# A change to a kernel

A Trainium2 kernel in raw Bass. Each change is traced through the code before it is run; then its result is given, and at the end why.

## The inputs

From the reference program:

~~~python
D_MODEL = 1024
BATCH = 1
SEQ = 512
DEPTH = 2
CHUNK = 64
SUB = 8
EPS = 1e-6
D_FF = 4 * D_MODEL
HALF_MIX = D_MODEL // 2
HG_DK = 128
HG_HEADS = HALF_MIX // 128
HG_DV = HALF_MIX // HG_HEADS
HG_KD = HG_HEADS * HG_DK
HG_VD = HG_HEADS * HG_DV
GLA_HEADS = HALF_MIX // 128
GLA_DV = HALF_MIX // GLA_HEADS
GLA_DK = GLA_DV // 2
GLA_KD = GLA_HEADS * GLA_DK
GLA_VD = GLA_HEADS * GLA_DV
GLA_GATE_RANK = 16
GLA_GATE_TEMP = 16.0
EVEN_SPLITS = (HG_KD, HG_KD, HG_VD, HG_VD, GLA_KD, GLA_KD, GLA_VD, GLA_VD, GLA_GATE_RANK)
EVEN_IN = 2 * HG_KD + 2 * HG_VD + 2 * GLA_KD + 2 * GLA_VD + GLA_GATE_RANK
EVEN_MIX = HG_VD + GLA_VD
MLA_HEADS = D_MODEL // 128
MLA_Q_RANK = 3 * D_MODEL // 8
MLA_KV_RANK = D_MODEL // 4
MLA_NOPE = 128
MLA_ROPE = 64
MLA_V = 128
ODD_SPLITS = (MLA_Q_RANK, MLA_KV_RANK, MLA_ROPE)
ODD_IN = MLA_Q_RANK + MLA_KV_RANK + MLA_ROPE
ROPE_THETA = 10000.0
Q_BLOCK = 128
MAX_POS_OFFSET = 8192
N_EVEN = (DEPTH + 1) // 2
N_ODD = DEPTH // 2
def setup_inputs(seed: int = 0) -> dict:
    key = jax.random.key(seed)
    ks = jax.random.split(key, 18)
    f32 = jnp.float32
    def dense(k, shape):
        return jax.random.normal(k, shape, f32) * shape[-2] ** -0.5
    def gain(k, shape):
        return 1.0 + 0.02 * jax.random.normal(k, shape, f32)
    x = jax.random.normal(ks[0], (BATCH, SEQ, D_MODEL), f32)
    offset = jax.random.randint(ks[1], (BATCH, 1), 0, MAX_POS_OFFSET, dtype=jnp.int32)
    positions = offset + jnp.arange(SEQ, dtype=jnp.int32)[None, :]
    return {
        'x': x,
        'positions': positions,
        'norm_gains': gain(ks[2], (DEPTH, 4, D_MODEL)),
        'ev_w_in': dense(ks[3], (N_EVEN, D_MODEL, EVEN_IN)),
        'hg_lb_table': 0.5 * jax.random.normal(ks[4], (N_EVEN + 1, HG_KD), f32),
        'gla_w_gate': dense(ks[5], (N_EVEN, GLA_GATE_RANK, GLA_KD)),
        'gla_b_gate': 0.1 * jax.random.normal(ks[6], (N_EVEN, GLA_KD), f32),
        'hg_out_norm': gain(ks[7], (N_EVEN, HG_DV)),
        'gla_out_norm': gain(ks[8], (N_EVEN, GLA_DV)),
        'ev_w_out': dense(ks[9], (N_EVEN, EVEN_MIX, D_MODEL)),
        'od_w_in': dense(ks[10], (N_ODD, D_MODEL, ODD_IN)),
        'mla_q_norm': gain(ks[11], (N_ODD, MLA_Q_RANK)),
        'mla_w_uq': dense(ks[12], (N_ODD, MLA_Q_RANK, MLA_HEADS * (MLA_NOPE + MLA_ROPE))),
        'mla_kv_norm': gain(ks[13], (N_ODD, MLA_KV_RANK)),
        'mla_w_ukv': dense(ks[14], (N_ODD, MLA_KV_RANK, MLA_HEADS * (MLA_NOPE + MLA_V))),
        'od_w_out': dense(ks[15], (N_ODD, MLA_HEADS * MLA_V, D_MODEL)),
        'mlp_w1': dense(ks[16], (DEPTH, D_MODEL, D_FF)),
        'mlp_w2': dense(ks[17], (DEPTH, D_FF, D_MODEL)),
    }
def setup_inputs(seed=0):
    import zlib
    import numpy as np
    out = dict(_drawn_inputs(seed))
    spreads = {}
    factors = {'hg_out_norm': 5.228, 'gla_out_norm': 5.345, 'mla_q_norm': 8.0, 'mla_kv_norm': 4.675}
    for name, (base, spread) in spreads.items():
        noise = np.random.default_rng([zlib.crc32(name.encode()), seed]).standard_normal(out[name].shape)
        drawn = base * np.exp(spread * noise) if base else spread * noise
        out[name] = __import__('jax').numpy.asarray(drawn.astype(out[name].dtype))
    for name, factor in factors.items():
        out[name] = (out[name] * factor).astype(out[name].dtype)
    return out
~~~

## The kernel

This version passes the check below. Parts that the changes do not touch are left out, as marked.

~~~python
from contextlib import ExitStack
import concourse.bass as bass
from concourse import mybir
ALU = mybir.AluOpType
ACT = mybir.ActivationFunctionType
F32 = mybir.dt.float32
F32R = mybir.dt.float32r
I32 = mybir.dt.int32
AX_X = mybir.AxisListType.X
P = 128
T = 512
D = 1024
KD = D // P
NT = T // P
# ... lines 15 to 28 left out
V_LB, V_BG, V_HGN, V_GLN, V_QN, V_KVN, V_ROWS = 64, 72, 74, 75, 76, 79, 81
STAGE, SPLIT = 2, 4
# ... lines 31 to 33 left out
PI_IN = 3.1415925
def trunk(nc, x, positions, norm_gains, ev_w_in, hg_lb_table, gla_w_gate, gla_b_gate, hg_out_norm,
# ... lines 36 to 39 left out
    PACK_OF = [0, 0, 1, 1, 2, 3, 4, 5]
    FIRST = [0, 2, 4, 5, 6, 7]
    def gate_col(o):
        return GR + (HEAD[o] - 4) * P if HEAD[o] >= 4 else HG + HEAD[o] * P
    def key_tiles(p):
        kind, a = PACKS[p]
        if kind == "gla":
            return [(("k", p), GK + a * P), (("q", p), GQ + a * P), (("z", p), None)]
        return [(("f", p), HF + a * P), (("q", p), HQ + a * P)]
    def value_tiles(p):
        kind, a = PACKS[p]
        return [(("v", o), (GV + (HEAD[o] - 4) * P) if kind == "gla" else HI + a * P)
                for o in range(8) if PACK_OF[o] == p]
# ... lines 53 to 72 stand in the diff
    tile_of_unit = []
    tile_no = {}
    unit_no = {}
    def add_tile(name, unit=None):
        tile_no[name] = len(tile_no)
        if unit is not None:
            tile_of_unit[unit] = tile_no[name]
    def add_unit(name, loads):
        unit_no[name] = len(units)
        units.append(loads)
        tile_of_unit.append(None)
        return unit_no[name]
# ... lines 85 to 88 left out
    for tile, col, *_ in SLOTS:
        if tile is not None:
            add_tile(tile, None if col is None else add_unit(tile, [((KD, P), 0, P, rows(w, col, col + P))]))
# ... lines 92 to 107 left out
    for what, c0 in (("mv", NOPE), ("mk", 0)):
# ... lines 109 to 140 left out
    with ExitStack() as ctx:
        def sb(name, shape, dt=F32, scope=ctx):
            return scope.enter_context(nc.sbuf_tensor(name, shape, dt))
        def sem(name):
            return ctx.enter_context(nc.semaphore(name))
        xT = sb("xT", [P, KD, T])
        h_hi = sb("h_hi", [P, KD, T], F32R)
        h_lo = sb("h_lo", [P, KD, T], F32R)
# ... lines 149 to 154 left out
        ident = sb("ident", [P, P])
# ... lines 156 to 158 left out
        vec = sb("vec", [P, V_ROWS])
# ... lines 160 to 162 left out
        sq = sb("sq", [P, 2, T])
        tmp = sb("tmp", [P, 2, T])
        rinv = sb("rinv", [P, 2, T])
# ... lines 166 to 168 left out
        with ExitStack() as s2:
            vbuf = sb("vbuf", [P, 4, T], F32, s2)
# ... lines 171 to 179 left out
            ke_t = sb("ke_t", [P, NT - 1, P], F32, s2)
# ... lines 181 to 203 left out
        bank = [ctx.enter_context(nc.psum_tensor(f"bank{b}", [P, T], F32)) for b in range(2)]
        pp = [ctx.enter_context(nc.psum_tensor(f"pp{b}", [P, LEVELS + 1, P], F32)) for b in range(2)]
        po = ctx.enter_context(nc.psum_tensor("po", [P, T], F32))
        misc = ctx.enter_context(nc.psum_tensor("misc", [P, T], F32))
        s_bank = [pp[0][:, 0:4, :], pp[0][:, 4:8, :], pp[1][:, 0:4, :]]
        s_bank = [v.rearrange("p a b -> p (a b)") for v in s_bank]
        t_bank = [pp[1][:, 4:8, :], misc[:, :].rearrange("p (a b) -> p a b", a=4)]
        x_in = [sem(f"x_in{i}") for i in range(4)]
        vec_in, consts_ready, vec_done = sem("vec_in"), sem("consts_ready"), sem("vec_done")
        vec_ready, pos_in, out_stored = sem("vec_ready"), sem("pos_in"), sem("out_stored")
        stage_in = [sem(f"stage_in{s}") for s in range(STAGE)]
        hi_ready, lo_ready = sem("hi_ready"), sem("lo_ready")
        tile_done = sem("tile_done")
        act_chain, dve_chain, pool_chain = sem("act_chain"), sem("dve_chain"), sem("pool_chain")
        x_ready = sem("x_ready")
        y_ready = {j: sem(f"y_ready{j}") for j in (1, 3, 5, 7)}
        sq_ready = [sem(f"sq_ready{j}") for j in range(9)]
        sq_used = [sem(f"sq_used{j}") for j in range(9)]
        r_ready = [sem(f"r_ready{j}") for j in range(9)]
        h_f32, h_high, h_ready = sem("h_f32"), sem("h_high"), sem("h_ready")
        f_sig, f_gate, f_log, b_ready = sem("f_sig"), sem("f_gate"), sem("f_log"), sem("b_ready")
        g_sig, gate_ready, q_ready, k_ready = sem("g_sig"), sem("gate_ready"), sem("q_ready"), sem("k_ready")
        v_ready, ga_ready, d_ready, e_ready = sem("v_ready"), sem("ga_ready"), sem("d_ready"), sem("e_ready")
        xl_ready, ket_done, ket_ready = sem("xl_ready"), sem("ket_done"), sem("ket_ready")
        kv_done, state_ready, p_done, p_read = sem("kv_done"), sem("state_ready"), sem("p_done"), sem("p_read")
        a_ready, o_done, o_sq, o_sum = sem("a_ready"), sem("o_done"), sem("o_sq"), sem("o_sum")
        o_rinv, o_read, mix_f32, mix_high, mix_ready = (sem("o_rinv"), sem("o_read"), sem("mix_f32"),
                                                        sem("mix_high"), sem("mix_ready"))
        c_ready, rope_ready, vt_ready, kt_ready = sem("c_ready"), sem("rope_ready"), sem("vt_ready"), sem("kt_ready")
        sin_arg, sin_ready, qn_ready, qr_ready = sem("sin_arg"), sem("sin_ready"), sem("qn_ready"), sem("qr_ready")
        s_done, nmax_ready, prob_exp, prob_ready = sem("s_done"), sem("nmax_ready"), sem("prob_exp"), sem("prob_ready")
        pt_done, pt_ready, pv_done, att_high, att_ready = (sem("pt_done"), sem("pt_ready"), sem("pv_done"),
                                                           sem("att_high"), sem("att_ready"))
        relu_ready = [sem(f"relu_ready{l}") for l in range(2)]
        hid_f32 = [sem(f"hid_f32_{l}") for l in range(2)]
        hid_high = [sem(f"hid_high{l}") for l in range(2)]
# ... lines 240 to 245 stand in the diff
        def says(name, s, value):
            read[tile_no[name]] = (s, value)
        for k in range(KD):
            says(("x", k), x_ready, k + 1)
            says(("eo", k), y_ready[1], k + 1)
            says(("oo", k), y_ready[5], k + 1)
# ... lines 252 to 256 left out
            if k < 7:
                says(("oi", k), c_ready if k < 5 else kr_read, k + 1 if k < 5 else k - 4)
            says(("mv", k // 4, k % 4), vt_ready, k + 1)
            says(("mk", k // 4, k % 4), kt_ready, k + 1)
            says(("qn", k // 2, k % 2), qn_ready, k + 1)
            says(("qr", k // 2, k % 2), rot_read, k + 1)
# ... lines 263 to 269 stand in the diff
            eng.wait_ge(*read[n])
        def wait_bank(eng, n, i=None):
            if i is None:
                if n >= 2:
                    wait_read(eng, n - 2)
            else:
                s, value = read[n - 2]
                eng.wait_ge(s, value + KD * (i - 1))
        def wait_tile(eng, n, i=0):
            eng.wait_ge(tile_done, n + 1 + 16 * i)
        def split_high(act, u, i=0):
# ... lines 281 to 283 left out
            if u >= SPLIT:
                act.wait_ge(tile_done, tile_of_unit[u - SPLIT] + 1 + 16 * i)
            n = unit_size(u)
            nc.scalar.copy(w_hi[:, u % SPLIT, 0:n], stage[:, u % STAGE, 0:n]).then_inc(hi_ready, 1)
        def split_low(dve, u, i=0):
# ... lines 289 to 292 left out
            nc.vector.tensor_tensor(w_lo[:, u % SPLIT, 0:n], stage[:, u % STAGE, 0:n],
                                    w_hi[:, u % SPLIT, 0:n].bitcast(F32), ALU.subtract).then_inc(lo_ready, 1)
        AHEAD_HI, AHEAD_LO = SPLIT, SPLIT - 1
        class Chain:
            def __init__(self, eng, s):
                self.eng, self.sem, self.n = eng, s, 0
            def link(self, ins, i=0, per=0):
                self.n += 1
                ins.then_inc(self.sem, 1)
                self.eng.wait_ge(self.sem, self.n + per * i)
# ... lines 303 to 309 left out
        def _(sp):
# ... lines 311 to 313 left out
            def stage_free(u, i=0):
                if u >= STAGE:
                    sp.wait_ge(hi_ready, u - STAGE + 1 + 16 * i)
                    sp.wait_ge(lo_ready, u - STAGE + 1 + 16 * i)
            def load(u):
                stage_free(u)
                for shape, c0, c1, src in units[u]:
                    size = shape[0] * shape[1]
                    slot = stage[:, u % STAGE, 0:size].rearrange("p (k c) -> p k c", k=shape[0])
# ... lines 323 to 354 left out
        def _(pool):
            nc.gpsimd.memset(ones[:, :], 1.0).then_inc(consts_ready, 1)
            nc.gpsimd.memset(eps[:, :], EPS).then_inc(consts_ready, 1)
            ch = Chain(pool, pool_chain)
# ... lines 359 to 396 left out
        def _(act):
            ch = Chain(act, act_chain)
# ... lines 399 to 408 left out
            def inv_rms(src, width, slot, ready):
                ch.link(nc.scalar.activation(rinv[:, slot, :], src, ACT.Ln, bias=eps[:, 0:1], scale=1.0 / width))
                nc.scalar.activation(rinv[:, slot, :], rinv[:, slot, :], ACT.Exp, scale=-0.5).then_inc(ready, 1)
            def pre_norm(j, xs, hs):
                for k in range(KD):
# ... lines 414 to 416 left out
                    nc.scalar.activation(sq[:, k % 2, :], xT[:, k, :], ACT.Square).then_inc(sq_ready[j], 1)
                act.wait_ge(sq_used[j], KD)
                inv_rms(misc[:, :], D, 0, r_ready[j])
                for k in range(KD):
                    act.wait_ge(h_f32, hs + k + 1)
                    nc.scalar.copy(h_hi[:, k, :], tmp[:, k % 2, :]).then_inc(h_high, 1)
            def y_square(j, ys, m):
# ... lines 424 to 426 left out
                nc.scalar.activation(sq[:, m % 2, :], y[:, m, :], ACT.Square).then_inc(sq_ready[j], 1)
# ... lines 428 to 440 left out
            nc.scalar.copy(ga_t[:, :], bank[n % 2][0:GATE_RANK, :]).then_inc(ga_ready, 1)
            pump(unit_no[("ga", 0)])
            def decay(p, lv):
# ... lines 444 to 452 left out
                elif lv == LEVELS:
                    nc.scalar.activation(d, d, ACT.Exp, scale=-s).then_inc(e_ready, 1)
                    if p >= 2:
                        act.wait_ge(state_ready, p - 1)
# ... lines 457 to 461 left out
            def evacuate(what, i):
                n = tile_no[(what, i)]
                ps = bank[n % 2][:, :]
                wait_tile(act, n)
                if what in ("q", "k") and i >= 3:
                    act.wait_ge(p_done, NT * FIRST[i - 2])
                if what == "f":
                    act.wait_ge(b_ready, i)
                    nc.scalar.activation(t_f[:, :], ps, ACT.Sigmoid).then_inc(f_sig, 1)
                elif what == "g":
# ... lines 472 to 474 left out
                    nc.scalar.activation(t_g[:, :], ps, ACT.Sigmoid).then_inc(g_sig, 1)
                elif what == "q":
                    scale = 1.0 if PACKS[i][0] == "hg" else GLA_DK ** -0.5
                    nc.scalar.activation(qs[i % 3], ps, ACT.Copy, scale=scale).then_inc(q_ready, 1)
                    if PACKS[i][0] == "hg":
                        act.wait_ge(f_gate, i + 1)
                        nc.scalar.activation(t_f[:, :], t_f[:, :], ACT.Ln).then_inc(f_log, 1)
                elif what == "k":
                    nc.scalar.activation(ks[i % 3], ps, ACT.Copy).then_inc(k_ready, 1)
# ... lines 484 to 489 stand in the diff
                        act.wait_ge(b_ready, i)
                    bg = vec[:, V_BG + i:V_BG + i + 1]
                    nc.scalar.activation(t_f[:, :], ps, ACT.Identity, bias=bg).then_inc(z_read, 1)
                    act.wait_ge(z_read, i + 1)
                    ch.link(nc.scalar.activation(t_g[:, :], t_f[:, :], ACT.Abs))
                    ch.link(nc.scalar.activation(t_g[:, :], t_g[:, :], ACT.Exp, scale=-1.0))
# ... lines 496 to 528 stand in the diff
                        y_square(j, 0, m - 1)
                    wait_tile(act, tile_no[(name, m)])
                    pump(unit_no[(name, m)])
                y_square(j, 0, KD - 1)
                post_norm(j)
            linear_out("eo", 1)
            pre_norm(2, KD, KD)
            def mlp(layer, j):
                n0, u0 = tile_no[("mlp", layer, 0, 0)], unit_no[("mlp", layer, 0, 0)]
                def group(i, last):
                    for m in range(2 * KD):
                        n = n0 + m
                        wait_tile(act, n, i)
                        if m < KD:
                            if m >= 2:
                                act.wait_ge(hid_f32[layer], m - 1 + KD * i)
                            nc.scalar.activation(sq[:, m % 2, :], bank[n % 2][:, :], ACT.Relu).then_inc(relu_ready[layer], 1)
                        if not last or m < 2 * KD - AHEAD_HI or layer == 0:
                            pump(u0 + m, i)
                        if m < KD:
                            act.wait_ge(hid_f32[layer], m + 1 + KD * i)
                            nc.scalar.copy(a_hi[:, m, :], tmp[:, m % 2, :]).then_inc(hid_high[layer], 1)
                        elif last and m > KD:
                            y_square(j, (GROUPS - 1) * KD, m - KD - 1)
                with act.Fori(0, GROUPS - 1) as i:
                    group(i, False)
                group(GROUPS - 1, True)
# ... lines 556 to 559 left out
            for m in range(5):
                n = tile_no[("oi", m)]
                wait_tile(act, n)
                nc.scalar.activation(y[:, m, :], bank[n % 2][:, :], ACT.Copy).then_inc(c_ready, 1)
# ... lines 564 to 566 left out
                nc.scalar.activation(sq[:, m % 2, :], y[:, m, :], ACT.Square).then_inc(sq_ready[8], 1)
# ... lines 568 to 574 left out
            for j, k in enumerate((3, 4, 0, 1, 2)):
                act.wait_ge(h_f32, 3 * KD + j + 1)
                nc.scalar.copy(h_hi[:, k, :], tmp[:, j % 2, :]).then_inc(h_high, 1)
# ... lines 578 to 580 left out
            for what in ("mv", "mk"):
                for g in range(2):
                    for j in range(4):
# ... lines 584 to 586 left out
                        nc.scalar.activation(dst, bank[n % 2][:, :], ACT.Copy).then_inc(
# ... lines 588 to 600 left out
            def att_out(h):
                act.wait_ge(pv_done, h + 1)
                nc.scalar.copy(a_hi[:, h, :], po[:, :]).then_inc(att_high, 1)
# ... lines 604 to 619 left out
        def _(dve):
            ch = Chain(dve, dve_chain)
            def pump(u, i=0):
                split_low(dve, u + AHEAD_LO, i)
            def pre_norm(j, layer, which, hs):
                dve.wait_ge(r_ready[j], 1)
                for k in range(KD + 1):
                    if 2 <= k < KD:
                        dve.wait_ge(h_ready, hs + k - 1)
                    if k < KD:
                        nc.vector.scalar_tensor_tensor(out=tmp[:, k % 2, :], in0=xT[:, k, :], scalar=gain(layer, which, k),
                                                       in1=rinv[:, 0, :], op0=ALU.mult, op1=ALU.mult).then_inc(h_f32, 1)
                    if k >= 1:
                        dve.wait_ge(h_high, hs + k)
                        nc.vector.tensor_tensor(h_lo[:, k - 1, :], tmp[:, (k - 1) % 2, :],
                                                h_hi[:, k - 1, :].bitcast(F32), ALU.subtract).then_inc(h_ready, 1)
# ... lines 636 to 643 left out
            nc.vector.tensor_copy(vec[:, :], misc[:, 0:V_ROWS]).then_inc(vec_ready, 1)
# ... lines 645 to 654 left out
            for k in range(KD):
                n = tile_no[("x", k)]
                wait_tile(dve, n)
                nc.vector.tensor_copy(xT[:, k, :], bank[n % 2][:, :]).then_inc(x_ready, 1)
# ... lines 659 to 663 left out
            def decayed(p, lv):
# ... lines 665 to 668 left out
                if lv < LEVELS:
                    L = 64 >> lv
                    nc.vector.tensor_tensor(halves(x_[:, lv, :], L)[:, :, 0, :], halves(k, L)[:, :, 0, :],
                                            halves(e, L)[:, :, 0, :], ALU.mult)
                    nc.vector.tensor_tensor(halves(x_[:, lv, :], L)[:, :, 1, :], halves(q, L)[:, :, 1, :],
                                            halves(e, L)[:, :, 1, :], ALU.mult).then_inc(xl_ready, 1)
                elif lv == LEVELS:
                    if p >= 1:
                        dve.wait_ge(ket_done, p)
                    nc.vector.tensor_tensor(ke[:, :], k, e, ALU.mult).then_inc(xl_ready, 1)
                else:
                    if p >= 2:
                        dve.wait_ge(o_done, FIRST[p - 1])
                    nc.vector.tensor_tensor(qes[p % 2], q, e, ALU.mult).then_inc(xl_ready, 1)
            def evacuate(what, i):
                n = tile_no[(what, i)]
                if what == "f":
                    a = PACKS[i][1]
                    dve.wait_ge(f_sig, i - 1)
                    ch.link(nc.vector.tensor_scalar(t_f[:, :], t_f[:, :], lbt[:, 5, a:a + 1], lbt[:, 4, a:a + 1],
                                                    ALU.mult, ALU.add))
                    nc.vector.tensor_scalar(ks[i % 3], t_f[:, :], -1.0, 1.0, ALU.mult, ALU.add).then_inc(f_gate, 1)
                elif what == "g":
                    dve.wait_ge(g_sig, i + 1)
                    if i >= GATE_SLOTS:
                        dve.wait_ge(mix_f32, i - GATE_SLOTS + 1)
                    nc.vector.tensor_tensor(y[:, i % GATE_SLOTS, :], bank[n % 2][:, :], t_g[:, :],
                                            ALU.mult).then_inc(gate_ready, 1)
                elif what == "z":
# ... lines 698 to 702 left out
            def cumulate(p):
                dve.wait_ge(f_log, p + 1)
                dve.wait_ge(f_gate, p + 1)
                for c in range(NT):
                    s = slice(c * P, (c + 1) * P)
                    ins = nc.vector.tensor_tensor_scan(b_sb[:, s], ones[:, :], t_f[:, s], 0.0, ALU.mult, ALU.add)
# ... lines 709 to 720 stand in the diff
                dve.wait_ge(mix_high, o + 1)
                nc.vector.tensor_tensor(a_lo[:, HEAD[o], :], sq[:, 1, :], a_hi[:, HEAD[o], :].bitcast(F32),
                                        ALU.subtract).then_inc(mix_ready, 1)
            def update_state(p):
                dve.wait_ge(kv_done, p + 1)
                kv = misc[:, 0:(NT - 1) * P].rearrange("p (c d) -> p c d", c=NT - 1)
                ch.link(nc.vector.tensor_copy(state[:, 0, :], kv[:, 0, :]))
                for cc in range(1, NT - 1):
                    ins = nc.vector.scalar_tensor_tensor(
                        out=state[:, cc, :], in0=state[:, cc - 1, :], scalar=e_last[:, p % 2, cc:cc + 1],
                        in1=kv[:, cc, :], op0=ALU.mult, op1=ALU.add)
                    if cc < NT - 2:
                        ch.link(ins)
                ins.then_inc(state_ready, 1)
# ... lines 735 to 742 stand in the diff
                nc.vector.tensor_tensor(pm, pp[idx % 2][:, :, :].rearrange("p l t -> p (l t)"),
                                        masks[:, :, :].rearrange("p l t -> p (l t)"), ALU.mult).then_inc(p_read, 1)
                dve.wait_ge(p_read, idx + 1)
                nc.vector.tensor_reduce(a_sb[:, idx % 4, :], pm.rearrange("p (l t) -> p t l", l=LEVELS + 1),
# ... lines 747 to 767 stand in the diff
                    wait_tile(dve, n)
                    nc.vector.tensor_copy(y[:, m, :], bank[n % 2][:, :]).then_inc(y_ready[j], 1)
                    pump(unit_no[(name, m)])
                    if name == "eo":
                        n = tile_no[("x2", m)]
                        wait_tile(dve, n)
                        nc.vector.tensor_copy(xT[:, m, :], bank[n % 2][:, :]).then_inc(x2_ready, 1)
            def mlp(layer, j):
                n0, u0 = tile_no[("mlp", layer, 0, 0)], unit_no[("mlp", layer, 0, 0)]
                nc.vector.memset(y[:, :, :], 0.0).then_inc(y_zero[layer], 1)
                dve.wait_ge(y_zero[layer], 1)
                def group(i, last):
                    for m in range(2 * KD):
                        n = n0 + m
                        if m < KD:
                            dve.wait_ge(relu_ready[layer], m + 1 + KD * i)
                            if m >= 2:
                                dve.wait_ge(hid_ready[layer], m - 1 + KD * i)
                            nc.vector.tensor_tensor(tmp[:, m % 2, :], sq[:, m % 2, :], bank[n % 2][:, :],
                                                    ALU.mult).then_inc(hid_f32[layer], 1)
                        else:
                            wait_tile(dve, n, i)
                            nc.vector.tensor_tensor(y[:, m - KD, :], y[:, m - KD, :], bank[n % 2][:, :],
                                                    ALU.add).then_inc(y_ready[j], 1)
                        if not last or m < 2 * KD - AHEAD_LO or layer == 0:
                            pump(u0 + m, i)
                        if m < KD:
                            dve.wait_ge(hid_high[layer], m + 1 + KD * i)
                            nc.vector.tensor_tensor(a_lo[:, m, :], tmp[:, m % 2, :], a_hi[:, m, :].bitcast(F32),
                                                    ALU.subtract).then_inc(hid_ready[layer], 1)
                with dve.Fori(0, GROUPS - 1) as i:
                    group(i, False)
                group(GROUPS - 1, True)
# ... lines 801 to 810 left out
            for dst, turn in ((sind, 0.0), (cosd, 0.25)):
# ... lines 812 to 822 left out
                ins = nc.vector.tensor_scalar(r_, r_, PI_IN, -PI_IN, ALU.min, ALU.max)
                if turn == 0.0:
                    ch.link(ins)
            ins.then_inc(sin_arg, 1)
# ... lines 827 to 829 left out
            def latents():
                order = ((3, V_KVN, 1), (4, V_KVN + 1, 1), (0, V_QN, 0), (1, V_QN + 1, 0), (2, V_QN + 2, 0))
                for j in range(6):
                    if 2 <= j < 5:
                        dve.wait_ge(h_ready, 3 * KD + j - 1)
                    if j < 5:
                        k, g, slot = order[j]
                        dve.wait_ge(r_ready[8], 1 if slot == 1 else 2)
                        nc.vector.scalar_tensor_tensor(out=tmp[:, j % 2, :], in0=y[:, k, :], scalar=vec[:, g:g + 1],
                                                       in1=rinv[:, slot, :], op0=ALU.mult, op1=ALU.mult).then_inc(h_f32, 1)
# ... lines 840 to 881 left out
            for j in range(4 * MLA_HEADS + 2):
# ... lines 883 to 889 left out
                if 1 <= j <= 4 * MLA_HEADS:
# ... lines 891 to 894 left out
                    nc.vector.tensor_scalar(prob[:, i % 3, 0:width], prob[:, i % 3, 0:width], stat[:, 2, i:i + 1], None,
                                            ALU.mult).then_inc(prob_ready, 1)
# ... lines 897 to 910 left out
            for m in range(2 * NT):
                n = tile_no[("out", m)]
                wait_tile(dve, n)
                nc.vector.tensor_copy(y[:, m, :], bank[n % 2][:, :]).then_inc(out_ready, 1)
        @block.tensor
        def _(pe):
            def mm3(dst, wh, wl, xh, xl_, first, last):
                nc.tensor.matmul(dst, wh, xl_, start=first, stop=False)
                nc.tensor.matmul(dst, wl, xh, start=False, stop=False)
                return nc.tensor.matmul(dst, wh, xh, start=False, stop=last)
            def slot(u, cols):
                n = unit_size(u)
                return (w_hi[:, u % SPLIT, 0:n].rearrange("p (k c) -> p k c", c=cols),
                        w_lo[:, u % SPLIT, 0:n].rearrange("p (k c) -> p k c", c=cols))
            def feature_tile(u, n, src_hi, src_lo, ready=None, base=0, i=None, kt=KD, k0=0, cols=P, c0=0, width=P, order=None):
                wh, wl = slot(u, cols)
                pe.wait_ge(lo_ready, u + 1 + (0 if i is None else 16 * (i - 1)))
                wait_bank(pe, n, i)
                for j, k in enumerate(order or range(kt)):
                    if ready is not None:
                        pe.wait_ge(ready, base + j + 1)
                    c = slice(c0, c0 + width)
                    ins = mm3(bank[n % 2][0:width, :], wh[:, k, c], wl[:, k, c], src_hi[:, k0 + k, :],
                              src_lo[:, k0 + k, :], j == 0, j == kt - 1)
                ins.then_inc(tile_done, 1)
            def sum_squares(j, k, total=KD, dst=misc, first=None, last=None):
                pe.wait_ge(sq_ready[j], k + 1)
                nc.tensor.matmul(dst[:, :], ones[:, :], sq[:, k % 2, :], start=(k == 0 if first is None else first),
                                 stop=(k == total - 1 if last is None else last)).then_inc(sq_used[j], 1)
# ... lines 940 to 944 left out
            nc.tensor.transpose(misc[:, 0:V_ROWS], vrows[:, :], ident[0:V_ROWS, 0:V_ROWS]).then_inc(vec_done, 1)
            for k in range(KD):
# ... lines 947 to 949 left out
                for t in range(NT):
                    ins = nc.tensor.transpose(bank[n % 2][:, t * P:(t + 1) * P], x_tok[:, t, k * P:(k + 1) * P], ident[:, :])
                ins.then_inc(tile_done, 1)
            pe.wait_ge(vec_ready, 1)
            norm_sums(0)
            n, u = tile_no[("ga", 0)], unit_no[("ga", 0)]
            feature_tile(u, n, h_hi, h_lo, h_ready, 0, cols=GATE_RANK, width=GATE_RANK)
            def project(tile, col):
                n = tile_no[tile]
                what, i = tile
                if what == "z":
                    pe.wait_ge(ga_ready, 1)
                    wait_bank(pe, n)
# ... lines 963 to 981 stand in the diff
                return slice(first, first + w_)
            def pairs(o, c):
                p, idx, r, s = PACK_OF[o], o * NT + c, head_rows(o), slice(c * P, (c + 1) * P)
                pe.wait_ge(xl_ready, (p + 1) * (LEVELS + 2))
                if idx >= 2:
                    pe.wait_ge(p_read, idx - 1)
                for lv in range(LEVELS):
                    nc.tensor.matmul(pp[idx % 2][:, lv, :], xls[p % 2][r, lv, s], xls[p % 2][r, lv, s],
                                     start=True, stop=True)
                nc.tensor.matmul(pp[idx % 2][:, LEVELS, :], ks[p % 3][r, s], qs[p % 3][r, s], start=True,
                                 stop=True).then_inc(p_done, 1)
            def outputs(o, c):
                p, idx, r, s = PACK_OF[o], o * NT + c, head_rows(o), slice(c * P, (c + 1) * P)
                if c == 0:
                    pe.wait_ge(v_ready, o + 1)
                    if o >= 1:
                        pe.wait_ge(o_read, o)
                pe.wait_ge(a_ready, idx + 1)
                ins = nc.tensor.matmul(po[:, s], vbuf[:, o % 4, s], a_sb[:, idx % 4, :], start=True, stop=(c == 0))
                if c >= 1:
                    pe.wait_ge(state_ready, p + 1)
# ... lines 1003 to 1017 stand in the diff
            def chunk_states(p):
# ... lines 1019 to 1052 stand in the diff
                                 order=HEAD if name == "eo" else None)
                    if m >= 1:
                        sum_squares(j, m - 1)
                    if name == "eo":
                        n = tile_no[("x2", m)]
                        pe.wait_ge(x_again, 16)
                        wait_bank(pe, n)
                        for t in range(NT):
                            ins = nc.tensor.transpose(bank[n % 2][:, t * P:(t + 1) * P],
                                                      x_tok[:, t, m * P:(m + 1) * P], ident[:, :])
                        ins.then_inc(tile_done, 1)
                sum_squares(j, KD - 1)
            def mlp(layer, j, hs):
                n0, u0 = tile_no[("mlp", layer, 0, 0)], unit_no[("mlp", layer, 0, 0)]
                def group(g, i=None, last=False):
                    n, u = n0 + 2 * KD * g, u0 + 2 * KD * g
                    for m in range(KD):
                        feature_tile(u + m, n + m, h_hi, h_lo, h_ready if g == 0 and m == 0 else None, hs, i)
                    for m in range(KD, 2 * KD):
                        ready = hid_ready[layer] if m == KD else None
                        feature_tile(u + m, n + m, a_hi, a_lo, ready, KD * (g if i is None else i), i)
                        if last and m > KD:
                            sum_squares(j, m - KD - 1)
                group(0)
                with pe.Fori(1, GROUPS - 1) as i:
                    group(1, i)
                group(GROUPS - 1, last=True)
                sum_squares(j, KD - 1)
            linear_out("eo", 1, mix_ready)
# ... lines 1082 to 1086 left out
            for m in range(7):
                feature_tile(unit_no[("oi", m)], tile_no[("oi", m)], h_hi, h_lo, h_ready if m == 0 else None, 2 * KD)
# ... lines 1089 to 1094 left out
            for g in range(2):
                u = unit_no[("mv", g)]
                wh, wl = slot(u, T)
                pe.wait_ge(lo_ready, u + 1)
                for t in range(NT):
# ... lines 1100 to 1102 left out
                    for k in range(KV_RANK_T):
                        pe.wait_ge(h_ready, 3 * KD + k + 1)
                        ins = mm3(bank[n % 2][:, :], h_hi[:, 3 + k, s], h_lo[:, 3 + k, s], wh[:, k, :], wl[:, k, :],
                                  k == 0, k == KV_RANK_T - 1)
                    ins.then_inc(tile_done, 1)
# ... lines 1108 to 1131 left out
            def transposes(j):
# ... lines 1133 to 1135 left out
                for kb in range(j % 4 + 1):
                    ins = nc.tensor.transpose(t_bank[j % 2][:, kb, :], prob[:, j % 3, kb * P:(kb + 1) * P], ident[:, :])
                ins.then_inc(pt_done, 1)
            def values(h):
# ... lines 1140 to 1142 left out
                for kb in range(NT):
                    ins = nc.tensor.matmul(po[:, kb * P:T], v_tok[:, kb, h * P:(h + 1) * P], p_t[:, kb, kb * P:T],
# ... lines 1145 to 1164 left out
            for m in range(2 * NT):
# ... lines 1166 to 1169 left out
                for k in range(4):
                    ins = nc.tensor.transpose(bank[n % 2][:, k * P:(k + 1) * P],
# ... lines 1172 to 1191 left out
~~~

## The check

Each version is built for the chip and then run in the instruction-level simulator with its race detector on. The run must end, and the outputs must be finite and agree with the reference within bounds. A version can fail by a data race, a semaphore race, a deadlock, NaN or inf, wrong values, a read of memory that it has not written, or a refusal by the build. The simulator fills memory that was never written with NaN and refuses most reads of bytes that still belong to an earlier tile.

## Change 1, to the kernel above

~~~diff
--- before.py
+++ after.py
@@ -53,20 +53,36 @@
     GATES = [(), (), (0, 1), (2, 3), (4,), (5,), (6, 7), ()]
     SLOTS = []
     for st in range(8):
-        todo = []
-        if st < 6:
-            todo += key_tiles(st)
-        todo += [(("g", o), gate_col(o)) for o in GATES[st]]
-        if 1 <= st < 7:
-            todo += value_tiles(st - 1)
+        values = value_tiles(st - 1) if 1 <= st < 7 else []
+        turned = [(("w", o), None) for (_, o), _ in values]
+        keys = key_tiles(st) if st < 6 else []
+        gates = [(("g", o), gate_col(o)) for o in GATES[st]]
+        todo = values + (keys or gates)[:1] + turned + (keys + gates)[1:]
         items = [(st - 1, lv) for lv in range(LEVELS + 2)] if 1 <= st < 7 else []
         groups = [(o, c) for o in range(8) if PACK_OF[o] == st - 2 for c in range(NT)] if st >= 2 else []
-        n = max(len(todo), 1)
-        todo += [(None, None)] * (n - len(todo))
+        todo = todo or [(None, None)] * NT
+        long_ = [i for i, (tile, col) in enumerate(todo) if col is not None or tile is None]
+        n = len(long_)
         for i, (tile, col) in enumerate(todo):
-            SLOTS.append((tile, col, items[i * len(items) // n:(i + 1) * len(items) // n],
-                          groups[i * len(groups) // n:(i + 1) * len(groups) // n],
-                          st if i == n - 1 and st < 6 else None))
+            a, b = (long_.index(i), long_.index(i) + 1) if i in long_ else (0, 0)
+            SLOTS.append((tile, col, items[a * len(items) // n:b * len(items) // n],
+                          groups[a * len(groups) // n:b * len(groups) // n],
+                          st if i == len(todo) - 1 and st < 6 else None))
+    SLOTS += [(None, None, [], [], None)] * 4
+    OUTPUTS, SQUARES, SUMS, MIXES = [[[] for _ in SLOTS] for _ in range(4)]
+    pending = []
+    for i, (tile, col, _, groups, _) in enumerate(SLOTS):
+        if col is not None or tile is None:
+            OUTPUTS[i] = pending
+            pending = groups
+            for o, c in OUTPUTS[i]:
+                if c == NT - 1:
+                    SQUARES[i].append(o)
+    square_slot = [i for i in range(len(SLOTS)) for _ in SQUARES[i]] + [len(SLOTS) - 2]
+    for o in range(8):
+        gap = min(square_slot[o + 1] - square_slot[o], 3)
+        MIXES[square_slot[o] + gap].append(o)
+        SUMS[square_slot[o] + gap - 1].append(o)
     def rows(w, c0, c1):
         return w[:, c0:c1].rearrange("(k p) c -> p k c", p=P)
     units = []
@@ -240,6 +256,7 @@
         hid_ready = [sem(f"hid_ready{l}") for l in range(2)]
         y_zero = [sem(f"y_zero{l}") for l in range(2)]
         x_again, x2_ready = sem("x_again"), sem("x2_ready")
+        v_raw = sem("v_raw")
         z_read, kr_read, rot_read = sem("z_read"), sem("kr_read"), sem("rot_read")
         out_ready = sem("out_ready")
         read = {}
@@ -263,7 +280,7 @@
         says(("ga", 0), ga_ready, 1)
         for (what, i) in [t for t, *_ in SLOTS if t is not None]:
             says((what, i), *{"f": (f_sig, i - 1), "g": (gate_ready, i + 1), "q": (q_ready, i + 1),
-                              "k": (k_ready, i + 1), "z": (z_read, i + 1), "v": (v_ready, i + 1)}[what])
+                              "k": (k_ready, i + 1), "z": (z_read, i + 1), "v": (v_raw, i + 1), "w": (v_ready, i + 1)}[what])
         for k in range(KD):
             says(("x2", k), x2_ready, k + 1)
         def wait_read(eng, n):
@@ -484,6 +501,8 @@
                 elif what == "v":
                     if i >= 4:
                         act.wait_ge(o_done, i - 3)
+                    nc.scalar.activation(vbuf[:, i % 4, :], ps, ACT.Copy).then_inc(v_raw, 1)
+                elif what == "w":
                     nc.scalar.activation(vbuf[:, i % 4, :], ps, ACT.Copy).then_inc(v_ready, 1)
                 elif what == "z":
                     if i >= 1:
@@ -496,33 +515,38 @@
                     nc.scalar.activation(t_g[:, :], t_g[:, :], ACT.Ln, bias=1.0).then_inc(f_log, 1)
             def head_square(o):
                 act.wait_ge(o_done, o + 1)
+                if o >= 1:
+                    act.wait_ge(o_sum, o)
+                    act.wait_ge(mix_ready, o)
                 nc.scalar.activation(sq[:, 0, :], po[:, :], ACT.Square).then_inc(o_sq, 1)
+                nc.scalar.activation(sq[:, 1, :], po[:, :], ACT.Copy).then_inc(o_read, 1)
             def head_norm(o):
                 act.wait_ge(o_sum, o + 1)
+                if o >= 1:
+                    act.wait_ge(mix_f32, o)
                 inv_rms(misc[:, :], P, 0, o_rinv)
+            def head_high(o):
                 act.wait_ge(mix_f32, o + 1)
                 nc.scalar.copy(a_hi[:, HEAD[o], :], sq[:, 1, :]).then_inc(mix_high, 1)
-            def group(o, c):
-                p = PACK_OF[o]
-                if c == 0 and FIRST[p] == o:
-                    act.wait_ge(ket_done, p + 1)
-                    nc.scalar.activation(ke_t[:, :, :].rearrange("p c d -> p (c d)"), misc[:, 0:(NT - 1) * P],
-                                         ACT.Copy).then_inc(ket_ready, 1)
-                if c == 0 and o >= 1:
-                    head_square(o - 1)
-                if c == 1 and o >= 1:
-                    head_norm(o - 1)
-            for tile, col, items, groups, end in SLOTS:
+            for i, (tile, col, items, groups, end) in enumerate(SLOTS):
                 if tile is not None:
                     evacuate(*tile)
                     if col is not None:
                         pump(unit_no[tile])
                 for p, lv in items:
                     decay(p, lv)
+                for o in SUMS[i]:
+                    head_norm(o)
+                for o in MIXES[i]:
+                    head_high(o)
+                for o in SQUARES[i]:
+                    head_square(o)
                 for o, c in groups:
-                    group(o, c)
-            head_square(7)
-            head_norm(7)
+                    p = PACK_OF[o]
+                    if c == 0 and FIRST[p] == o:
+                        act.wait_ge(ket_done, p + 1)
+                        nc.scalar.activation(ke_t[:, :, :].rearrange("p c d -> p (c d)"), misc[:, 0:(NT - 1) * P],
+                                             ACT.Copy).then_inc(ket_ready, 1)
             def linear_out(name, j):
                 for m in range(KD):
                     if m >= 1:
@@ -709,12 +733,9 @@
                 ins.then_inc(b_ready, 1)
             def head_gate(o):
                 dve.wait_ge(o_rinv, o + 1)
-                if o >= 1:
-                    dve.wait_ge(mix_ready, o)
                 g = V_HGN if HEAD[o] < 4 else V_GLN
-                nc.vector.scalar_tensor_tensor(out=sq[:, 1, :], in0=po[:, :], scalar=vec[:, g:g + 1],
-                                               in1=rinv[:, 0, :], op0=ALU.mult, op1=ALU.mult).then_inc(o_read, 1)
-                dve.wait_ge(o_read, o + 1)
+                ch.link(nc.vector.scalar_tensor_tensor(out=sq[:, 1, :], in0=sq[:, 1, :], scalar=vec[:, g:g + 1],
+                                                       in1=rinv[:, 0, :], op0=ALU.mult, op1=ALU.mult))
                 dve.wait_ge(gate_ready, o + 1)
                 nc.vector.tensor_tensor(sq[:, 1, :], sq[:, 1, :], y[:, o % GATE_SLOTS, :], ALU.mult).then_inc(mix_f32, 1)
             def head_low(o):
@@ -735,8 +756,6 @@
             def group(o, c):
                 idx = o * NT + c
                 pm = tmp[:, :, :].rearrange("p a t -> p (a t)")
-                if c == 1 and o >= 1:
-                    head_gate(o - 1)
                 dve.wait_ge(p_done, idx + 1)
                 if idx >= 1:
                     dve.wait_ge(a_ready, idx)
@@ -747,21 +766,21 @@
                                         AX_X, ALU.add).then_inc(a_ready, 1)
                 if c == 1 and FIRST[PACK_OF[o]] == o:
                     update_state(PACK_OF[o])
-                if c == 1 and o >= 1:
-                    head_low(o - 1)
-            for tile, col, items, groups, end in SLOTS:
+            for i, (tile, col, items, groups, end) in enumerate(SLOTS):
                 if tile is not None:
                     evacuate(*tile)
                     if col is not None:
                         pump(unit_no[tile])
+                for o in MIXES[i]:
+                    head_gate(o)
                 for p, lv in items:
                     decayed(p, lv)
                 if end is not None:
                     cumulate(end)
+                for o in MIXES[i]:
+                    head_low(o)
                 for o, c in groups:
                     group(o, c)
-            head_gate(7)
-            head_low(7)
             def linear_out(name, j):
                 for m in range(KD):
                     n = tile_no[(name, m)]
@@ -963,19 +982,15 @@
                     nc.tensor.matmul(bank[n % 2][:, :], w_gate[:, i * P:(i + 1) * P], ga_t[:, :], start=True,
                                      stop=True).then_inc(tile_done, 1)
                     return
-                u = unit_no[tile]
-                if what != "v":
-                    feature_tile(u, n, h_hi, h_lo)
+                if what == "w":
+                    pe.wait_ge(v_raw, i + 1)
+                    wait_bank(pe, n)
+                    for t in range(NT):
+                        ins = nc.tensor.transpose(bank[n % 2][:, t * P:(t + 1) * P],
+                                                  vbuf[:, i % 4, t * P:(t + 1) * P], ident[:, :])
+                    ins.then_inc(tile_done, 1)
                     return
-                wh, wl = slot(u, P)
-                pe.wait_ge(lo_ready, u + 1)
-                wait_bank(pe, n)
-                for t in range(NT):
-                    s = slice(t * P, (t + 1) * P)
-                    for k in range(KD):
-                        ins = mm3(bank[n % 2][:, s], h_hi[:, k, s], h_lo[:, k, s], wh[:, k, :], wl[:, k, :],
-                                  k == 0, k == KD - 1)
-                ins.then_inc(tile_done, 1)
+                feature_tile(unit_no[tile], n, h_hi, h_lo)
             def head_rows(o):
                 w_ = P if HEAD[o] < 4 else GLA_DK
                 first = (o - FIRST[PACK_OF[o]]) * w_
@@ -1003,15 +1018,17 @@
                     ins = nc.tensor.matmul(po[:, s], state[r, c - 1, :], qes[p % 2][r, s], start=False, stop=True)
                 if c == NT - 1:
                     ins.then_inc(o_done, 1)
+            misc_read = []
             def head_sum(o):
                 pe.wait_ge(o_sq, o + 1)
+                pe.wait_ge(*misc_read[-1])
+                misc_read.append((o_rinv, o + 1))
                 nc.tensor.matmul(misc[:, :], ones[:, :], sq[:, 0, :], start=True, stop=True).then_inc(o_sum, 1)
             def transpose_keys(p):
                 pe.wait_ge(xl_ready, (p + 1) * (LEVELS + 2))
-                if p >= 1:
-                    pe.wait_ge(state_ready, p)
-                if FIRST[p] >= 2:
-                    pe.wait_ge(o_rinv, FIRST[p] - 1)
+                if misc_read:
+                    pe.wait_ge(*misc_read[-1])
+                misc_read.append((ket_ready, p + 1))
                 for c in range(NT - 1):
                     ins = nc.tensor.transpose(misc[:, c * P:(c + 1) * P], ke[:, c * P:(c + 1) * P], ident[:, :])
                 ins.then_inc(ket_done, 1)
@@ -1019,34 +1036,28 @@
                 heads = [o for o in range(8) if PACK_OF[o] == p]
                 pe.wait_ge(ket_ready, p + 1)
                 pe.wait_ge(v_ready, heads[-1] + 1)
-                if FIRST[p] >= 1:
-                    pe.wait_ge(o_rinv, FIRST[p])
+                pe.wait_ge(*misc_read[-1])
+                misc_read.append((state_ready, p + 1))
                 for c in range(NT - 1):
                     s = slice(c * P, (c + 1) * P)
                     for o in heads:
                         r = head_rows(o)
                         ins = nc.tensor.matmul(misc[r, s], ke_t[:, c, r], vbuf[:, o % 4, s], start=True, stop=True)
                 ins.then_inc(kv_done, 1)
-            def group(o, c):
-                first = FIRST[PACK_OF[o]] == o
-                if c == 1 and o >= 1:
-                    head_sum(o - 1)
-                if c == 0 and first:
-                    transpose_keys(PACK_OF[o])
-                pairs(o, c)
-                if c == 1 and first:
-                    chunk_states(PACK_OF[o])
-                if c >= 1:
-                    outputs(o, c - 1)
-                elif o >= 1:
-                    outputs(o - 1, NT - 1)
-            for tile, col, items, groups, end in SLOTS:
+            for i, (tile, col, items, groups, end) in enumerate(SLOTS):
                 if tile is not None:
                     project(tile, col)
+                for o, c in OUTPUTS[i]:
+                    outputs(o, c)
+                for o in SUMS[i]:
+                    head_sum(o)
                 for o, c in groups:
-                    group(o, c)
-            outputs(7, NT - 1)
-            head_sum(7)
+                    first = FIRST[PACK_OF[o]] == o
+                    if c == 0 and first:
+                        transpose_keys(PACK_OF[o])
+                    pairs(o, c)
+                    if c == 1 and first:
+                        chunk_states(PACK_OF[o])
             def linear_out(name, j, ready):
                 for m in range(KD):
                     feature_tile(unit_no[(name, m)], tile_no[(name, m)], a_hi, a_lo, ready if m == 0 else None,
~~~

### Trace

1. Hunks, in order.
 - Schedule: new `todo` order, `w` tiles, `long_`, four empty tail slots, and the tables `OUTPUTS`, `SQUARES`, `SUMS`, `MIXES`.
 - Semaphore `v_raw`, and read records for `v` and `w`.
 - ACT: `v` and `w` evacuate to `vbuf`. `head_square` also copies `po` to `sq[:, 1]`. `head_norm` and `head_high` are split.
 - DVE: `head_gate` works in place on `sq[:, 1]`; `head_low` moves.
 - PE: `v` becomes a feature tile and `w` is four transposes. `misc` is guarded by `misc_read`. Outputs run one long slot late.

2. The slot list by hand, with `FIRST = [0,2,4,5,6,7]`, packs 0 and 1 GLA.
 - 0-2: k0 q0 z0. 3-9: v0 v1 k1 w0 w1 q1 z1. 10-17: v2 v3 f2 w2 w3 q2 g0 g1.
 - 18-23: v4 f3 w4 q3 g2 g3. 24-28: v5 f4 w5 q4 g4. 29-33: v6 f5 w6 q5 g5. 34-37: v7 g6 w7 g7.
 - 38-41 are empty slots with head 7's groups; 42-45 are the tail, so the length is 46.
 - Stage 2 has 6 long slots for 8 groups: cuts 0,1,2,4,5,6,8. So (0,2) and (0,3) fall in slot 12 and (0,3) is output in slot 15.
 - The last output of heads 0..7 falls in slots 15, 18, 22, 24, 29, 34, 38, 42; the sentinel is 44.
 - Gaps are 3,3,2,3,3,3,3,2. `SUMS` are 17,20,23,26,31,36,40,43; `MIXES` are 18,21,24,27,32,37,41,44.

3. Can a gap of 1 occur? ACT runs `head_norm` before `head_square` in a slot, so a gap of 1 would stop it waiting for its own later square. The least gap is 2, so the square always lies in an earlier slot than the sum.

4. Value path. PE `w` does `pe.wait_ge(v_raw, i + 1)`, and ACT counts `v_raw` once per `v`, in order. The transposes read `vbuf[:, i % 4, ...]` and end with `tile_done`; ACT waits for that tile before overwriting the same slot with `v_ready`. That orders the read before the rewrite. Layout: the feature tile is [column, token], and transposing each 128-token piece gives [token, column] at columns t*128, as the removed code gave. Operands are SBUF float32 with a float32 identity into PSUM, the form already used on `x_tok`.

5. Reuse of `vbuf`: v4 (slot 18) waits for `o_done` 1, signalled in slot 15. v5 (24) needs 2, from slot 18. v6 (29) needs 3, from 22. v7 (34) needs 4, from 24. `chunk_states` for those heads precedes their last output on PE, and the Trainium skill states that matmuls complete in program order. No cycle.

6. Tile counts. Each `w` calls `add_tile` with no unit, and `project` increments `tile_done` once for it. `read` has a record for `w`, so `wait_bank` at n+2 finds one. w4 waits for v4 (`v_raw` 5), q3 for f3. ACT pumps only where `col is not None`, so units stay in slot order. Eight more tiles leave later parity unchanged.

7. `misc`, PE order:
 - slot 10 `transpose_keys(0)`, record `ket_ready` 1; slot 11 `chunk_states(0)`, `state_ready` 1; slot 17 `head_sum(0)`, `o_rinv` 1; slot 18 `transpose_keys(1)` waits for `o_rinv` 1.
 - Middle: 23 `head_sum(2)`, 24 transpose (waits `o_rinv` 3), 25 states, 26 `head_sum(3)` (waits `state_ready` 3).
 - End: 38 transpose, 39 states, 40 sum(6), 43 sum(7).
 Each writer waits for the previous reader, and `misc_read` is non-empty at the first sum. `o_rinv` comes from the Exp after the linked Ln that reads `misc`, so it covers the read.

8. `sq` and `po`. Copy into `sq[:, 1]` waits for `mix_ready, o`, which closes DVE's `head_low(o-1)` read. Square into `sq[:, 0]` waits for `o_sum, o`. Does DVE see the copy before `head_gate`? It waits for `o_rinv, o + 1`, incremented by ACT later than the copy; ACT is strict FIFO by the Trainium skill and the linked Ln lies between. `decayed` likewise signals two writes by the second. `outputs(o, 0)` waits for `o_read, o`, now on the second ACT read of `po`. The in-place product is linked before the next read. The removed `mix_ready` wait in `head_gate` has moved to ACT's copy.

9. `rinv` slot 0: `head_norm(o)` waits for `mix_f32, o`, signalled after DVE's linked read. The gate inputs: g0 is at 16 and mixed at 18; g7 at 37, mixed at 44. `GATE_SLOTS` is not printed. Is 2 conceivable? Then g7 would wait on head 5's mix in its own slot; but the old order also evacuated g7 before `head_gate(5)`, which ran in that slot's groups, and it passed. With 3 or more, g7 needs at most `mix_f32` 5, from slot 32.

10. Deadlock in a dense slot, 18. PE: v4, outputs (1,2) and (1,3), transpose (needs `o_rinv` 1, ACT slot 17), pairs. ACT: evacuate, decay, `head_high(0)` (DVE `head_gate(0)`, placed before DVE's items), `head_square(1)` (`mix_ready` 1, DVE's `head_low(0)`), key copy. DVE: gate, items (ACT's decay is already past), low, groups. Nothing points back. Slot 24 has the same shape with heads 2 and 3.

11. Delayed outputs. `a_sb[:, idx % 4, :]` is rewritten after `p_done, idx + 1`; no slot holds over two groups, so output idx-4 was issued earlier on PE. `update_state(1)` follows `kv_done` 2 in slot 19, while pack 0's outputs end at 18; pack 5's states are at 39 against head 6's output at 38. `ks[0]` rewritten by f3 at 19 follows `p_done` 8, seen by DVE in slot 17. `qes` for pack 5 (slot 37) needs `o_done` 6, from 34.

12. Ends. In stage 1 the items finish in slot 8 and `cumulate(1)` runs in 9, so `b_sb` is read before rewriting. The output projection waits for `mix_ready` 8, from slot 44. The Pool lines are left out.

13. Weighing: no fault was found. The riskiest new access is ACT's copy of `po` into the shared `sq[:, 1]`; `act.wait_ge(mix_ready, o)` closes it against DVE, and `o_read` closes `po` against PE. The forecast is a pass, with residual doubt over the lines left out.

Verdict before the run: it passes the check (chance of passing: 88 in 100).

### Result

The version passed the check.

## Why change 1 passed

A near version deadlocked:

~~~text
DeadlockException: Deadlock detected!
simulate(): machine quiescent with 15 timeline(s) still parked — deadlock:
  Core 0: ACT waits for DVE, DVE waits for ACT.
  The program has branches, so an instruction said to be still to come may never run.
  Core 0: ACT is stuck at I-1097 (Activation, kernel.py:518): mix_ready (Sem180) is 2 and must be >= 3. DVE I-2763 (TensorTensor, kernel.py:740) would add 1, but co
~~~

From that version to this one:

~~~diff
--- before.py
+++ after.py
@@ -79,6 +79,9 @@
                 if c == NT - 1:
                     SQUARES[i].append(o)
-                    SUMS[min(i + 2, len(SLOTS) - 3)].append(o)
-                    MIXES[min(i + 3, len(SLOTS) - 2)].append(o)
+    square_slot = [i for i in range(len(SLOTS)) for _ in SQUARES[i]] + [len(SLOTS) - 2]
+    for o in range(8):
+        gap = min(square_slot[o + 1] - square_slot[o], 3)
+        MIXES[square_slot[o] + gap].append(o)
+        SUMS[square_slot[o] + gap - 1].append(o)
     def rows(w, c0, c1):
         return w[:, c0:c1].rearrange("(k p) c -> p k c", p=P)
~~~

The tightest place is slot 24. Head 2's last output falls in slot 22 and head 3's in slot 24. There ACT runs `head_square(3)`, which executes `act.wait_ge(mix_ready, o)` with o = 3. The third `mix_ready` comes from DVE's `head_low(2)`, which needs `mix_high` 3 from ACT's own `head_high(2)`.

The near version put that mix at `min(i + 3, len(SLOTS) - 2)`, slot 25, so ACT waited in slot 24 for something it would enable only in slot 25. The message shows this: on ACT, `mix_ready` "is 2 and must be >= 3", and DVE's TensorTensor "would add 1". That TensorTensor is likely `head_low(2)`. DVE's own stuck wait is cut off; `f_sig` for f4 in slot 25 is likely.

Now `gap = min(square_slot[o + 1] - square_slot[o], 3)` gives 2 for head 2, so its sum is in slot 23 and its mix in slot 24. Inside a slot ACT runs `MIXES` before `SQUARES`, and DVE reaches `head_gate(2)` and `head_low(2)` without needing head 3's square. The rule comes from the code: each head's mix must come, in ACT's program order, before the next head's square.

On a chip. No chip run of this version is shown, and a pass in the simulator leaves that open.

The trace in hindsight. The forecast was right. Step 10 decided it, on the slots of step 2: it ran mix before square in slot 18 and named slot 24 as the same shape with heads 2 and 3, exactly where the near version stopped. Step 3 showed that the least gap is 2. Recounted, the last outputs at 15, 18, 22, 24, 29, 34, 38, 42, the sums and the mixes agree.

Step 9 rested on the unprinted `GATE_SLOTS` and on the old kernel's pass; its argument that 2 would have hung there is sound, and this pass settles the doubt. Step 12 left the unprinted Pool lines open; the pass settles them for the simulator.

To carry over. When a pipeline of stages is laid over uneven slots by a fixed offset, list the slot of every item and check, at the closest pair, that each engine issues what frees a shared buffer before its own wait for that buffer.
